# A change to a kernel

A Trainium2 kernel in Tile. Each change is traced through the code before it is run; then its result is given, and at the end why.

## The inputs

From the reference program:

~~~python
D_MODEL = 1024
BATCH = 1
SEQ = 1024
DEPTH = 1
CHUNK = 64
N_BRANCH = 3
BRANCH_WIDTH = D_MODEL // 2
POOL_WINDOWS = (2, 4, 8, 16)
N_POOL_GROUPS = len(POOL_WINDOWS)
POOL_GROUP = BRANCH_WIDTH // N_POOL_GROUPS
CONV_K = 3
SB_HEAD_DIM = 64
SB_HEADS = BRANCH_WIDTH // SB_HEAD_DIM
Q_BLOCK = 128
RMS_EPS = 1e-6
IN_SIZES = (BRANCH_WIDTH,) * 10 + (N_BRANCH * D_MODEL,)
N_IN = sum(IN_SIZES)
kernel_name = "hybrid_pool_conv_stickbreak_block"
_drawn_inputs = setup_inputs
def setup_inputs(seed: int = 0) -> dict:
    key = jax.random.key(seed)
    ks = jax.random.split(key, 10)
    f32 = jnp.float32
    x = jax.random.normal(ks[0], (BATCH, SEQ, D_MODEL), f32)
    pre_norm_g = 1.0 + 0.05 * jax.random.normal(ks[1], (DEPTH, D_MODEL), f32)
    w_in = jax.random.normal(ks[2], (DEPTH, D_MODEL, N_IN), f32) * D_MODEL ** -0.5
    pool_w = jax.random.normal(ks[3], (DEPTH, N_POOL_GROUPS, POOL_GROUP, POOL_GROUP), f32) * POOL_GROUP ** -0.5
    pool_scale = 1.0 + 0.1 * jax.random.normal(ks[4], (DEPTH, BRANCH_WIDTH), f32)
    conv_w = jax.random.normal(ks[5], (DEPTH, CONV_K, BRANCH_WIDTH), f32) * CONV_K ** -0.5
    conv_b = 0.01 * jax.random.normal(ks[6], (DEPTH, BRANCH_WIDTH), f32)
    w_branch = jax.random.normal(ks[7], (DEPTH, N_BRANCH, BRANCH_WIDTH, D_MODEL), f32) * BRANCH_WIDTH ** -0.5
    w_out = jax.random.normal(ks[8], (DEPTH, D_MODEL, D_MODEL), f32) * D_MODEL ** -0.5
    post_norm_g = 1.0 + 0.05 * jax.random.normal(ks[9], (DEPTH, D_MODEL), f32)
    return {"x": x, "pre_norm_g": pre_norm_g, "w_in": w_in, "pool_w": pool_w,
            "pool_scale": pool_scale, "conv_w": conv_w, "conv_b": conv_b,
            "w_branch": w_branch, "w_out": w_out, "post_norm_g": post_norm_g}
def setup_inputs(seed=0):
    import zlib
    import numpy as np
    out = dict(_drawn_inputs(seed))
    spreads = {}
    factors = {'conv_b': 8.0}
    for name, (base, spread) in spreads.items():
        noise = np.random.default_rng([zlib.crc32(name.encode()), seed]).standard_normal(out[name].shape)
        drawn = base * np.exp(spread * noise) if base else spread * noise
        out[name] = __import__('jax').numpy.asarray(drawn.astype(out[name].dtype))
    for name, factor in factors.items():
        out[name] = (out[name] * factor).astype(out[name].dtype)
    return out
~~~

## The kernel

This version passes the check below.

~~~python
from contextlib import ExitStack
import concourse.bass as bass
import concourse.tile as tile
from concourse import mybir
from concourse.masks import make_identity
from concourse._compat import with_exitstack
F32 = mybir.dt.float32
F32R = mybir.dt.float32r
AF = mybir.ActivationFunctionType
ALU = mybir.AluOpType
PSUM = bass.MemoryType.PSUM
P = 128
D = 1024
S = 1024
KB = D // P
HALF = 512
BW = 512
NB = BW // P
EPS = 1e-6
MASKED = -2.0 ** 60
WINDOWS = (2, 4, 8, 16)
PAD = 16
(POOL_V, POOL_G, CONV_X, CONV_GB, CONV_GC, CONV_G, SB_Q, SB_K, SB_V, SB_G, MERGE) = (4 * i for i in range(11))
HALVES = (slice(0, HALF), slice(HALF, S))
TOP, BOT = slice(0, 64), slice(64, P)
def f32(ap):
    return ap.bitcast(F32)
@with_exitstack
def hybrid_block_kernel(ctx, tc, x, g_pre, w_in, pool_w, pool_scale, conv_w, conv_b, w_branch, w_out, g_post, out):
    nc = tc.nc
    op = lambda name, bufs, **kw: ctx.enter_context(tc.tile_pool(name=name, bufs=bufs, **kw))
    const = op("const", 1)
    ps_g = op("ps_g", 3, space=PSUM)
    wraw = op("wraw", 3, side="right")
    wsp = op("wsp", 3)
    bigp = op("big", KB)
    def h_tiles(name):
        return [[bigp.tile([P, 4, HALF], F32R, tag="big", name=f"{name}{kh}_{t}") for t in range(2)] for kh in range(2)]
    hh, hl = h_tiles("hh"), h_tiles("hl")
    def block_halves(blocks):
        return [w_in[b, kh] for b in blocks for kh in range(2)]
    order = []
    for blocks in ([SB_K, SB_V], [SB_V + 1, SB_K + 1, SB_Q + 1], [SB_V + 2, SB_K + 2, SB_Q + 2],
                   [SB_G, SB_V + 3, SB_K + 3, SB_Q + 3], [SB_G + 1, SB_G + 2, SB_G + 3]):
        order += block_halves(blocks)
    ready = []
    def split(raw, hi, lo, eng):
        nc.scalar.copy(hi, raw)
        eng.tensor_tensor(out=lo, in0=raw, in1=f32(hi), op=ALU.subtract)
    def weight(raw, eng):
        hi = wsp.tile([P, HALF], F32R, tag="hi", name="w_hi")
        lo = wsp.tile([P, HALF], F32R, tag="lo", name="w_lo")
        split(raw, hi, lo, eng)
        return hi, lo
    def loaded(src, eng):
        raw = wraw.tile([P, HALF], F32, tag="raw", name="w_raw")
        nc.sync.dma_start(raw, src)
        return weight(raw, eng)
    def stationary():
        for n, src in enumerate(order):
            yield loaded(src, nc.vector if n < 4 else nc.gpsimd)
        first = plan[0][1]
        for kh in range(2):
            yield loaded(w_in[first[0], kh], nc.gpsimd)
        for d in range(KB):
            yield loaded(w_branch[2 * KB + d], nc.vector)
        for what, n in plan:
            if what == "branch":
                yield loaded(w_branch[n], nc.gpsimd)
            else:
                yield from pair_parts(n, n is first)
    source = stationary()
    def next_w(ahead=2):
        while len(ready) < 1 + ahead:
            got = next(source, None)
            if got is None:
                break
            ready.append(got)
        return ready.pop(0)
    plan = [("pair", (POOL_G + g, POOL_V + g)) for g in range(NB)]
    for c in range(NB):
        plan += [("pair", (CONV_X + c, CONV_GC + c)), ("pair", (CONV_GB + c, CONV_G + c))]
    for b in (2, 0, 1):
        for d in range(0, KB, 2):
            plan.append(("pair", (MERGE + b * KB + d, MERGE + b * KB + d + 1)))
            if b == 0 or b == 1 and d < 4:
                plan += [("branch", b * KB + d), ("branch", b * KB + d + 1)]
    plan += [("branch", KB + d) for d in range(4, KB)]
    held = {}
    def pair_parts(pair, first):
        a = {}
        for key, n, kh in (("11", pair[0], 0), ("21", pair[1], 0), ("22", pair[1], 1), ("12", pair[0], 1)):
            a[key] = held["raw"].tile([P, HALF], F32, tag="raw", name="s_raw")
            nc.sync.dma_start(a[key], w_in[n, kh])
        def total(a, b, how):
            o = held["sum"].tile([P, HALF], F32, tag="s", name="s")
            nc.vector.tensor_tensor(out=o, in0=a, in1=b, op=how)
            return o
        if not first:
            yield weight(a["11"], nc.gpsimd)
        s1 = total(a["21"], a["22"], ALU.add)
        s2 = total(s1, a["11"], ALU.subtract)
        yield weight(s2, nc.vector if first else nc.gpsimd)
        if not first:
            yield weight(a["12"], nc.gpsimd)
        yield weight(total(a["11"], a["21"], ALU.subtract), nc.gpsimd)
        yield weight(s1, nc.gpsimd)
        yield weight(a["22"], nc.gpsimd)
        yield weight(total(a["12"], s2, ALU.subtract), nc.gpsimd)
    expo = const.tile([P, 4], F32, name="expo")
    nc.gpsimd.memset(expo, -0.5)
    warm = const.tile([P, 1], F32, name="warm")
    nc.scalar.activation(warm, expo[:, 0:1], AF.Sigmoid)
    ident = const.tile([P, P], F32, name="ident")
    make_identity(nc, ident)
    ones = const.tile([P, 1], F32, name="ones")
    nc.gpsimd.memset(ones, 1.0)
    zeros = const.tile([P, 1], mybir.dt.bfloat16, name="zeros")
    ident_r = const.tile([P, P], F32R, name="ident_r")
    mask_r = const.tile([P, P], F32R, name="mask_r")
    pscale_sb = const.tile([P, NB], F32, name="pscale_sb")
    convw_sb = const.tile([P, NB, 3], F32, name="convw_sb")
    convb_sb = const.tile([P, NB], F32, name="convb_sb")
    rcnt = const.tile([P, 4, PAD], F32, name="rcnt")
    cnt = const.tile([P, PAD], F32, name="cnt")
    def load_small():
        nc.vector.memset(zeros, 0.0)
        nc.scalar.copy(ident_r, ident)
        future = wraw.tile([P, HALF], F32, tag="raw", name="future")[:, 0:P]
        nc.vector.memset(future, 0.0)
        nc.gpsimd.affine_select(out=future, in_=future, pattern=[[-1, P]], compare_op=ALU.is_gt, fill=MASKED, base=0,
                                channel_multiplier=1)
        nc.scalar.copy(mask_r, future)
        nc.sync.dma_start(pscale_sb, pool_scale)
        nc.sync.dma_start(convw_sb, conv_w)
        nc.sync.dma_start(convb_sb, conv_b)
        for t in range(PAD):
            nc.gpsimd.memset(cnt[:, t:t + 1], float(t + 1))
        for gi, w in enumerate(WINDOWS):
            nc.vector.tensor_scalar(out=rcnt[:, gi, :], in0=cnt, scalar1=float(w), scalar2=None, op0=ALU.min)
            nc.vector.reciprocal(out=rcnt[:, gi, :], in_=rcnt[:, gi, :])
    def half_block(ps, ws, t):
        n = 0
        for k in range(KB):
            hi, lo = ws[k // 4]
            a = slice(k % 4 * P, (k % 4 + 1) * P)
            for l, r in ((hi, hh), (hi, hl), (lo, hh)):
                nc.tensor.matmul(ps, l[:, a], r[k // 4][t][:, k % 4, :], start=(n == 0), stop=(n == 3 * KB - 1))
                n += 1
            yield k
    def block(post):
        ws = [next_w(), next_w()]
        for t in range(2):
            ps = ps_g.tile([P, HALF], F32, tag="g", name="g_ps")
            for k in half_block(ps, ws, t):
                if k == KB - 1:
                    post(t, ps)
                yield
    def run(gen):
        for _ in gen:
            pass
    def evict(o, ps, t):
        if t == 0:
            nc.scalar.copy(o, ps)
        else:
            nc.vector.tensor_copy(o, ps)
    def copy_into(o):
        return lambda t, ps: evict(o[:, HALVES[t]], ps, t)
    y_sb = []
    ysb_stack = ExitStack()
    ysb_pool = ysb_stack.enter_context(tc.tile_pool(name="ysb", bufs=4, side="right"))
    qk_stack = ExitStack()
    qkp = qk_stack.enter_context(tc.tile_pool(name="qk", bufs=3))
    def tmp_tile():
        return qkp.tile([P, S], F32, tag="tmp", name="tmp", bufs=2)
    ops = {}
    def part(tag, name, **kw):
        return qkp.tile([P, S], F32R, tag=tag, name=name, **kw)
    def sub(o, a, b):
        nc.vector.tensor_tensor(out=o, in0=a, in1=f32(b), op=ALU.subtract)
    def k_parts(p):
        def post(t, ps):
            ts = HALVES[t]
            if t == 0:
                ops["k", p] = [(part("k", "khi"), part("kl", "klo", bufs=3)) for _ in range(2)]
            for side, other, (hi, lo) in zip((TOP, BOT), (BOT, TOP), ops["k", p]):
                nc.scalar.copy(hi[side, ts], ps[side, :])
                sub(lo[side, ts], ps[side, :], hi[side, ts])
                nc.scalar.copy(hi[other, ts], ps[side, :])
                nc.scalar.copy(lo[other, ts], f32(lo[side, ts]))
        return post
    def q_parts(p):
        def post(t, ps):
            ts = HALVES[t]
            if t == 0:
                ops["q", p] = [part("q", "qa"), part("q", "qb")]
            for side, other, q in zip((TOP, BOT), (BOT, TOP), ops["q", p]):
                nc.scalar.copy(q[side, ts], ps[side, :])
                sub(q[other, ts], ps[side, :], q[side, ts])
        return post
    with tc.tile_pool(name="xp", bufs=1) as xp, tc.tile_pool(name="ps_s", bufs=2, space=PSUM) as ps_s:
        g_bc = xp.tile([P, D], F32, tag="g", name="g_bc")
        nc.scalar.dma_start(g_bc, g_pre.broadcast_to([P, D]))
        xns = []
        def normed(i):
            xt = xp.tile([P, D], F32, tag="xt", name="xt", bufs=8)
            nc.sync.dma_start(xt, x[i * P:(i + 1) * P, :])
            junk = xp.tile([P, D], F32, tag="junk", name="junk")
            ssq = xp.tile([P, 1], F32, tag="ssq", name="ssq", bufs=4)
            nc.scalar.activation(junk, xt, AF.Square, accum_out=ssq)
            var = xp.tile([P, 1], F32, tag="var", name="var", bufs=4)
            nc.vector.tensor_scalar(out=var, in0=ssq, scalar1=1.0 / D, scalar2=EPS, op0=ALU.mult, op1=ALU.add)
            r = xp.tile([P, 1], F32, tag="rstd", name="rstd", bufs=4)
            nc.gpsimd.tensor_tensor(out=r, in0=var, in1=expo[:, 0:1], op=ALU.pow)
            nc.vector.scalar_tensor_tensor(out=xt, in0=xt, scalar=r, in1=g_bc, op0=ALU.mult, op1=ALU.mult)
            xns.append(xt)
        def transposed(i):
            ts = slice(i % 4 * P, (i % 4 + 1) * P)
            for kh in range(2):
                tp = ps_s.tile([P, 4, P], F32, tag="xtp", name="xtp", bufs=4)
                for j in range(4):
                    k = 4 * kh + j
                    nc.tensor.transpose(tp[:, j, :], xns[i][:, k * P:(k + 1) * P], ident)
                hi, lo = hh[kh][i // 4][:, :, ts], hl[kh][i // 4][:, :, ts]
                nc.scalar.copy(hi, tp)
                nc.vector.tensor_tensor(out=lo, in0=tp, in1=f32(hi), op=ALU.subtract)
        for i in range(4):
            normed(i)
        first_w = [next_w(0), next_w(0)]
        for i in range(4):
            transposed(i)
        for i in range(4, 8):
            normed(i)
        q_w = qkp.tile([P, 2, S], F32R, tag="vc", name="q_w", bufs=1)
        second_w = []
        for kh, ks in enumerate(HALVES):
            raw = wraw.tile([P, HALF], F32, tag="raw", name="w_raw")
            nc.sync.dma_start(raw, w_in[SB_Q, kh])
            split(raw, q_w[:, 0, ks], q_w[:, 1, ks], nc.gpsimd)
            second_w.append((q_w[:, 0, ks], q_w[:, 1, ks]))
        blocks = list(zip((first_w, second_w), (k_parts(0), q_parts(0))))
        for t in range(2):
            for ws, post in blocks:
                ps = ps_g.tile([P, HALF], F32, tag="g", name="g_ps")
                run(half_block(ps, ws, t))
                if t == 0 and post is blocks[0][1]:
                    for i in range(4, 8):
                        transposed(i)
                post(t, ps)
    load_small()
    def silu_block(s):
        def post(t, ps):
            nc.scalar.activation(s[:, HALVES[t]], ps, AF.Sigmoid)
            nc.vector.tensor_tensor(out=s[:, HALVES[t]], in0=ps, in1=s[:, HALVES[t]], op=ALU.mult)
        return block(post)
    with tc.tile_pool(name="wt", bufs=3) as wtp, \
            tc.tile_pool(name="au", bufs=3) as au, tc.tile_pool(name="ps_z", bufs=2, space=PSUM) as ps_z, \
            tc.tile_pool(name="ps_w", bufs=2, space=PSUM) as ps_w, \
            tc.tile_pool(name="ps_o", bufs=1, space=PSUM) as ps_o:
        def k_block(p):
            yield from block(k_parts(p))
        def q_block(p):
            yield from block(q_parts(p))
        def v_block(p):
            t = tmp_tile()
            yield from block(copy_into(t))
            ops["vt", p] = t
            if p == 0:
                v_split(0)
        def v_split(p):
            t = ops["vt", p]
            vc = qkp.tile([P, KB, 2, P], F32R, tag="vc", name="vc", bufs=1)
            for b in range(2):
                tp = ps_w.tile([P, 4, 2, 64], F32, tag="tp", name="tp")
                for j in range(4):
                    tok = (4 * b + j) * P
                    nc.tensor.transpose(tp[:, j].rearrange("p a b -> p (a b)"), t[:, tok:tok + P], ident)
                js = slice(4 * b, 4 * b + 4)
                for s in range(2):
                    h_at, l_at = (TOP, BOT) if s == 0 else (BOT, TOP)
                    nc.scalar.copy(vc[:, js, s, h_at], tp[:, :, s, :])
                    sub(vc[:, js, s, l_at], tp[:, :, s, :], vc[:, js, s, h_at])
            ops["v", p] = vc
        def g_block(p):
            s = tmp_tile()
            yield from silu_block(s)
            ops["g", p] = s
            if p < 3:
                nc.gpsimd.tensor_tensor(out=y_sb[p], in0=y_sb[p], in1=s, op=ALU.mult)
        def fillers(p):
            gens = ([v_block(0), v_block(1), k_block(1), q_block(1)], [v_block(2), k_block(2), q_block(2)],
                    [g_block(0), v_block(3), k_block(3), q_block(3)], [g_block(1), g_block(2), g_block(3)])[p]
            for g in gens:
                yield from g
        def logits(p, s, i):
            n = (i + 1) * P
            q = ops["q", p][s]
            k, kl = ops["k", p][s]
            qs = slice(i * P, n)
            sp = au.tile([P, S], F32, tag="sp", name="sp", bufs=4)
            sn = au.tile([P, S], F32, tag="sn", name="sn", bufs=2)
            mid = (i + 1) // 2 * P if n > HALF else 0
            for c0, c1 in ((mid, n), (0, mid)):
                if c0 == c1:
                    continue
                w = c1 - c0
                z = ps_z.tile([P, HALF], F32, tag="z", name="z")
                nc.tensor.matmul(z[:, :w], q[:, qs], k[:, c0:c1], start=True, stop=False)
                if c1 == n:
                    nc.tensor.matmul(z[:, w - P:w], ident_r, mask_r, start=False, stop=False)
                nc.tensor.matmul(z[:, :w], q[:, qs], kl[:, c0:c1], start=False, stop=True)
                nc.scalar.activation(sn[:, c0:c1], z[:, :w], AF.Sigmoid, scale=-0.125)
                nc.scalar.activation(sp[:, c0:c1], z[:, :w], AF.Sigmoid, scale=0.125)
            rev = sn[:, 0:n][:, ::-1]
            nc.vector.tensor_tensor_scan(out=rev, data0=rev, data1=zeros.to_broadcast([P, n]), initial=1.0, op0=ALU.mult,
                                         op1=ALU.max)
            nc.gpsimd.tensor_tensor(out=sp[:, 0:n - 1], in0=sp[:, 0:n - 1], in1=sn[:, 1:n], op=ALU.mult)
            ops["w", p, s, i] = sp
        def transposes(p, s, i):
            sp = ops.pop(("w", p, s, i))
            key = ("wt", p, s, i // 2)
            wh, wl = ops.setdefault(key, ([], []))
            qsub = slice((i % 2) * P, (i % 2) * P + P)
            for c, j0 in enumerate(range(0, i + 1, 4)):
                j1 = min(i + 1, j0 + 4)
                m = j1 - j0
                if c >= len(wh):
                    wh.append(wtp.tile([P, 4, 2 * P], F32R, tag="wh", name="wh"))
                    wl.append(wtp.tile([P, 4, 2 * P], F32R, tag="wl", name="wl"))
                tp = ps_w.tile([P, 4, P], F32, tag="tp", name="tp")
                for j in range(j0, j1):
                    nc.tensor.transpose(tp[:, j - j0, :], sp[:, j * P:(j + 1) * P], ident)
                nc.scalar.copy(wh[c][:, 0:m, qsub], tp[:, 0:m, :])
                sub(wl[c][:, 0:m, qsub], tp[:, 0:m, :], wh[c][:, 0:m, qsub])
        def values(p, s, i):
            wh, wl = ops.pop(("wt", p, s, i // 2))
            vc = ops["v", p]
            rows, other = (BOT, TOP) if s else (TOP, BOT)
            if len(y_sb) <= p:
                y_sb.append(ysb_pool.tile([P, S], F32, tag="ysb", name="ysb"))
            o = ps_o.tile([P, 2 * P], F32, tag="o", name="o")
            for j in range(i + 1):
                cs = slice(0, 2 * P) if j < i else slice(P, 2 * P)
                for wt in (wl, wh):
                    nc.tensor.matmul(o[:, cs], vc[:, j, s, :], wt[j // 4][:, j % 4, cs],
                                     start=(j == 0 and wt is wl), stop=(j == i and wt is wh))
            low = au.tile([P, 2 * P], F32, tag="low", name="low", bufs=2)
            nc.scalar.copy(low[rows, :], o[other, :])
            nc.vector.tensor_tensor(out=y_sb[p][rows, (i - 1) * P:(i + 1) * P], in0=o[rows, :], in1=low[rows, :], op=ALU.add)
        steps = [(p, s, i) for p in range(4) for s in range(2) for i in range(KB)]
        LAG = 3
        AHEAD = 6
        fill = None
        for n in range(len(steps) + LAG + 1):
            if n < len(steps):
                p, s, i = steps[n]
                at = 8 * s + i
                if at == 0:
                    if fill is not None:
                        run(fill)
                    fill = fillers(p)
                    total = (64, 48, 64, 48)[p]
                    used = AHEAD
                    for _ in range(AHEAD):
                        next(fill, None)
                logits(p, s, i)
            else:
                at = 15
            if p == 3:
                done = total * (8 * s + i + 1 + max(0, n - len(steps) + 1)) // (16 + LAG)
            else:
                done = total * (at + 1) // 16
            quota = max(0, done - used)
            used += quota
            for _ in range(quota // 2):
                next(fill, None)
            if 0 <= n - LAG < len(steps):
                transposes(*steps[n - LAG])
            for _ in range(quota - quota // 2):
                next(fill, None)
            m = n - LAG - 1
            if m >= 0 and steps[m][2] % 2 == 1:
                values(*steps[m])
                if steps[m][1:] == (1, KB - 1) and steps[m][0] < 3:
                    v_split(steps[m][0] + 1)
        run(fill)
        for ts in HALVES:
            nc.vector.tensor_tensor(out=y_sb[3][:, ts], in0=y_sb[3][:, ts], in1=ops["g", 3][:, ts], op=ALU.mult)
    qk_stack.close()
    def pool_of(name, bufs, **kw):
        stack = ExitStack()
        return stack.enter_context(tc.tile_pool(name=name, bufs=bufs, reuse_waits="tile", **kw)), stack.close
    dram = op("dram", 1, space=bass.MemoryType.DRAM)
    def kept(name, n):
        return [dram.tile([P, S], F32, tag=f"{name}{i}", name=f"{name}{i}") for i in range(n)]
    proj_d, gp_d, gc_d, yp_d, yc_d = kept("proj", KB), kept("gp", KB), kept("gc", KB), kept("yp", NB), kept("yc", NB)
    def split_y(y, pool):
        hi = pool.tile([P, S], F32R, tag="yhi", name="yhi")
        lo = pool.tile([P, S], F32R, tag="ylo", name="ylo")
        split(y, hi, lo, nc.vector)
        return hi, lo
    def branch_proj(ys, weights, post, banks):
        whi, wlo = weights
        for t in range(2):
            pp = banks.tile([P, HALF], F32, tag="pp", name="pp")
            n = 0
            for k in range(NB):
                a = slice(k * P, (k + 1) * P)
                yh, yl = ys[k]
                for l, r in ((wlo, yh), (whi, yl), (whi, yh)):
                    nc.tensor.matmul(pp, l[:, a], r[:, HALVES[t]], start=(n == 0), stop=(n == 3 * NB - 1))
                    n += 1
            post(HALVES[t], pp)
    ps_p = op("ps_p", 3, space=PSUM)
    tpool = op("quarters", 6, reuse_waits="tile")
    (b11, b12), (b21, b22) = [[(hh[kh][t], hl[kh][t]) for t in range(2)] for kh in range(2)]
    def quarter(name):
        return tuple(tpool.tile([P, 4, HALF], F32R, tag="t", name=f"{name}{x}") for x in "hl")
    t1, t2, t3 = quarter("t1"), quarter("t2"), quarter("t3")
    t4 = b12
    ysp, close_ysp = pool_of("ysp", 4)
    stp, close_stp = pool_of("stp", 2)
    def build_quarters(j):
        def temp():
            return stp.tile([P, HALF], F32, tag="q", name="q", bufs=6)
        def whole(b):
            o = temp()
            nc.vector.tensor_tensor(out=o, in0=f32(b[0][:, j, :]), in1=f32(b[1][:, j, :]), op=ALU.add)
            return o
        def minus(a, b, q):
            o = temp()
            nc.vector.tensor_tensor(out=o, in0=a, in1=b, op=ALU.subtract)
            split(o, q[0][:, j, :], q[1][:, j, :], nc.vector)
            return o
        f12, f22 = whole(b12), whole(b22)
        d1 = minus(f12, whole(b11), t1)
        d2 = minus(f22, d1, t2)
        minus(f22, f12, t3)
        minus(whole(b21), d2, t4)
    def product(b):
        hi, lo = next_w()
        at_g = turn[0] % 5 < 3
        bank = ps_g.tile([P, HALF], F32, tag="g", name="g_ps") if at_g else held["q"].tile([P, HALF], F32, tag="q", name="q_ps")
        turn[0] += 1
        n = 0
        for j in range(4):
            a = slice(j * P, (j + 1) * P)
            for l, r in ((hi, b[0]), (hi, b[1]), (lo, b[0])):
                nc.tensor.matmul(bank, l[:, a], r[:, j, :], start=(n == 0), stop=(n == 11))
                n += 1
        return bank
    turn = [0]
    early = []
    early += [product(b11), product(b21)]
    y_parts = [split_y(y, ysp) for y in y_sb]
    ysb_stack.close()
    held["raw"] = op("sraw", 5, side="right", reuse_waits="tile")
    held["sum"] = op("ssum", 3, side="right", reuse_waits="tile")
    for d in range(KB):
        o = stp.tile([P, S], F32, tag="o", name="proj")
        branch_proj(y_parts, next_w(), lambda ts, pp: nc.scalar.copy(o[:, ts], pp), ps_p)
        nc.sync.dma_start(proj_d[d], o)
        if d % 2 == 0:
            build_quarters(d // 2)
    close_stp()
    close_ysp()
    gpool = op("gates", 4, side="right", reuse_waits="tile")
    tmps = op("tmps", 1, side="right", reuse_waits="tile")
    held["q"] = op("ps_q", 2, space=PSUM, reuse_waits="tile")
    def run_pair(fin0, fin1, mid=None):
        m1, u2, u3 = [tmps.tile([P, HALF], F32, tag=t, name=t) for t in ("m1", "u2", "u3")]
        p1, p2 = early or (product(b11), None)
        nc.scalar.copy(m1, p1)
        if p2 is not None:
            fin0(0, p2, m1)
            early.clear()
        added(u2, product(t2), m1)
        if p2 is None:
            fin0(0, product(b21), m1)
        added(u3, product(t3), u2)
        m5 = product(t1)
        added(u2, m5, u2)
        fin1(1, m5, u3)
        fin1(0, product(t4), u3)
        if mid is not None:
            mid()
        fin0(1, product(b22), u2)
    def added(o, ps, add):
        nc.vector.tensor_tensor(out=o, in0=ps, in1=add, op=ALU.add)
    def copy_fin(o):
        return lambda t, ps, add: added(o[:, HALVES[t]], ps, add)
    def gate_fin(g):
        def fin(t, ps, add):
            o = g[:, HALVES[t]]
            added(o, ps, add)
            nc.scalar.activation(o, o, AF.Sigmoid)
        return fin
    def summed(ps, add):
        u = gpool.tile([P, HALF], F32, tag="pr", name="u", bufs=2)
        added(u, ps, add)
        return u
    def silu_fin(s):
        def fin(t, ps, add):
            u = summed(ps, add)
            nc.scalar.activation(s[:, HALVES[t]], u, AF.Sigmoid)
            nc.vector.tensor_tensor(out=s[:, HALVES[t]], in0=u, in1=s[:, HALVES[t]], op=ALU.mult)
        return fin
    def times_fin(o):
        def fin(t, ps, add):
            u = summed(ps, add)
            nc.vector.tensor_tensor(out=o[:, HALVES[t]], in0=u, in1=o[:, HALVES[t]], op=ALU.mult)
        return fin
    def padded(pool, tag, bufs=1):
        return pool.tile([P, PAD + S], F32, tag=tag, name=tag, bufs=bufs)
    def conv_branch(pool, mid):
        for c in range(NB):
            xc = padded(pool, "pb2")[:, PAD:]
            z = padded(pool, "pb0")
            nc.vector.memset(z[:, 0:PAD], 0.0)
            run_pair(copy_fin(xc), copy_fin(z[:, PAD:]), mid if c == 0 else None)
            nc.vector.tensor_tensor(out=z[:, PAD:], in0=z[:, PAD:], in1=xc, op=ALU.mult)
            acc = padded(pool, "pb1")[:, PAD:]
            nc.vector.tensor_scalar(out=acc, in0=z[:, PAD - 2:PAD - 2 + S], scalar1=convw_sb[:, c, 0:1],
                                    scalar2=convb_sb[:, c:c + 1], op0=ALU.mult, op1=ALU.add)
            for j in (1, 2):
                nc.vector.scalar_tensor_tensor(out=acc, in0=z[:, PAD - 2 + j:PAD - 2 + j + S], scalar=convw_sb[:, c, j:j + 1],
                                               in1=acc, op0=ALU.mult, op1=ALU.add)
            s = gpool.tile([P, S], F32, tag="g", name="sig")
            run_pair(times_fin(acc), silu_fin(s))
            nc.vector.tensor_tensor(out=s, in0=acc, in1=s, op=ALU.mult)
            nc.sync.dma_start(yc_d[c], s)
    def pool_branch(pool):
        raw = wraw.tile([P, HALF], F32, tag="raw", name="pw")
        pw_hi = pool.tile([P, HALF], F32R, tag="pwh", name="pwh", bufs=1)
        pw_lo = pool.tile([P, HALF], F32R, tag="pwl", name="pwl", bufs=1)
        nc.sync.dma_start(raw, pool_w)
        split(raw, pw_hi, pw_lo, nc.vector)
        def mix(gi, s, ph, pl):
            a = slice(gi * P, (gi + 1) * P)
            for t in range(2):
                mx = ps_p.tile([P, HALF], F32, tag="pp", name="mx")
                for n, (l, r) in enumerate(((pw_lo, ph), (pw_hi, pl), (pw_hi, ph))):
                    nc.tensor.matmul(mx, l[:, a], r[:, HALVES[t]], start=(n == 0), stop=(n == 2))
                nc.vector.scalar_tensor_tensor(out=s[:, HALVES[t]], in0=mx, scalar=pscale_sb[:, gi:gi + 1],
                                               in1=s[:, HALVES[t]], op0=ALU.mult, op1=ALU.mult)
            nc.sync.dma_start(yp_d[gi], s)
        last = None
        for gi, w in enumerate(WINDOWS):
            v, nxt, spare = padded(pool, "v", 2), padded(pool, "pb1"), padded(pool, "pb2")
            cur = v
            for b_ in (v, nxt, spare):
                nc.vector.memset(b_[:, 0:PAD], 0.0)
            s = gpool.tile([P, S], F32, tag="g", name="sig")
            run_pair(silu_fin(s), copy_fin(v[:, PAD:]), last)
            sh = 1
            while sh < w:
                nc.vector.tensor_tensor(out=nxt[:, PAD:], in0=cur[:, PAD:], in1=cur[:, PAD - sh:PAD + S - sh], op=ALU.add)
                cur, nxt, spare = nxt, spare, nxt
                sh *= 2
            hd = pool.tile([P, PAD], F32, tag="phd", name="phd", bufs=1)
            nc.vector.tensor_tensor(out=hd, in0=cur[:, PAD:2 * PAD], in1=rcnt[:, gi, :], op=ALU.mult)
            nc.vector.scalar_tensor_tensor(out=nxt[:, PAD:], in0=cur[:, PAD:], scalar=1.0 / w, in1=v[:, PAD:],
                                           op0=ALU.mult, op1=ALU.subtract)
            nc.vector.tensor_tensor(out=nxt[:, PAD:2 * PAD], in0=hd, in1=v[:, PAD:2 * PAD], op=ALU.subtract)
            ph = gpool.tile([P, S], F32R, tag="g", name="ph")
            pl = gpool.tile([P, S], F32R, tag="g", name="pl")
            split(nxt[:, PAD:], ph, pl, nc.vector)
            last = lambda gi=gi, s=s, ph=ph, pl=pl: mix(gi, s, ph, pl)
        return last
    def gate_pair():
        gs = [gpool.tile([P, S], F32, tag="g", name="g") for _ in range(2)]
        run_pair(gate_fin(gs[0]), gate_fin(gs[1]))
        return gs
    def part_of(src, ts):
        o = gpool.tile([P, HALF], F32, tag="pr", name="pr", bufs=2)
        nc.sync.dma_start(o, src[:, ts])
        return o
    def parts_in_dram(d):
        return [part_of(proj_d[d], ts) for ts in HALVES]
    work, close_work = pool_of("work", 2)
    conv_branch(work, pool_branch(work))
    close_work()
    for d in range(0, KB, 2):
        prs = parts_in_dram(d)
        for i, g in enumerate(gate_pair()):
            for ts, pr in zip(HALVES, prs if i == 0 else parts_in_dram(d + 1)):
                nc.vector.tensor_tensor(out=g[:, ts], in0=g[:, ts], in1=pr, op=ALU.mult)
            nc.sync.dma_start(proj_d[d + i], g)
    ypp, close_ypp = pool_of("ypp", 4)
    def y_parts_of(srcs):
        parts = []
        for src in srcs:
            hi = ypp.tile([P, S], F32R, tag="yhi", name="yhi")
            lo = ypp.tile([P, S], F32R, tag="ylo", name="ylo")
            for ts in HALVES:
                split(part_of(src, ts), hi[:, ts], lo[:, ts], nc.vector)
            parts.append((hi, lo))
        return parts
    def merged(ys, d, g, prs, take):
        def post(ts, pp):
            nc.vector.tensor_tensor(out=g[:, ts], in0=pp, in1=g[:, ts], op=ALU.mult)
            nc.gpsimd.tensor_tensor(out=g[:, ts], in0=prs[0 if ts is HALVES[0] else 1], in1=g[:, ts], op=ALU.add)
            if take is not None:
                take(d, ts, g[:, ts])
        branch_proj(ys, next_w(), post, ps_p)
        if take is None:
            nc.sync.dma_start(proj_d[d], g)
    def gated(ys, pairs=KB // 2):
        for d in range(0, 2 * pairs, 2):
            prs = parts_in_dram(d)
            for i, g in enumerate(gate_pair()):
                merged(ys, d + i, g, prs if i == 0 else parts_in_dram(d + 1), None)
    m_parts = {}
    def take_merged(d, ts, m):
        if d not in m_parts:
            o = tpool.tile([P, 2, S], F32R, tag="t", name="m") if d < 4 else bigp.tile([P, 2, S], F32R, tag="big", name="m")
            m_parts[d] = (o[:, 0, :], o[:, 1, :])
        split(m, m_parts[d][0][:, ts], m_parts[d][1][:, ts], nc.vector)
    def out_weight(o, d, es):
        raw = wraw.tile([P, HALF], F32, tag="raw", name="wo_raw")
        nc.sync.dma_start(raw, w_out[d, :, es])
        split(raw, o[:, 0, :], o[:, 1, :], nc.gpsimd)
        return o[:, 0, :], o[:, 1, :]
    wo = ([], [])
    def taken_back():
        back = tpool.tile([P, 2, S], F32, tag="t", name="back")
        for d in range(KB):
            if d < 4:
                m = back[:, d % 2, :]
                nc.sync.dma_start(m, proj_d[d])
                take_merged(d, slice(0, S), m)
            if d % 2 == 0:
                o = bigp.tile([P, 4, HALF], F32R, tag="big", name="oh")
            wo[0].append(out_weight(o[:, d % 2 * 2:d % 2 * 2 + 2, :], d, HALVES[0]))
            yield d
    coming_back = taken_back()
    waiting = []
    def take(*merged_half):
        waiting.append(merged_half)
        if len(waiting) > 1:
            take_merged(*waiting.pop(0))
        next(coming_back, None)
    gated(y_parts_of(yp_d))
    y_conv = y_parts_of(yc_d)
    gated(y_conv, 2)
    gs = gate_pair() + gate_pair()
    next(coming_back)
    for d in range(4, KB):
        merged(y_conv, d, gs[d - 4], parts_in_dram(d), take)
    take_merged(*waiting.pop(0))
    for _ in coming_back:
        pass
    close_ypp()
    wo1p = op("wo1", KB, reuse_waits="tile")
    fin = op("fin", 1, reuse_waits="tile")
    late = tpool.tile([P, 2, S], F32, tag="t", name="late")
    gpost_sb, junk = late[:, 0, :], late[:, 1, 0:HALF]
    nc.sync.dma_start(gpost_sb, g_post.broadcast_to([P, D]))
    for d in range(KB):
        wo[1].append(out_weight(wo1p.tile([P, 2, HALF], F32R, tag="wo", name="wo"), d, HALVES[1]))
    def out_products(i, ps, ds, h, es):
        a = slice(i * P, (i + 1) * P)
        for d in ds:
            (mh, ml), (oh, ol) = m_parts[d], wo[h][d]
            for n, (l, r) in enumerate(((ml, oh), (mh, ol), (mh, oh))):
                nc.tensor.matmul(ps, l[:, a], r[:, es], start=(d == 0 and n == 0), stop=(d == KB - 1 and n == 2))
    turn = [0]
    def out_bank():
        turn[0] += 1
        return (ps_g.tile([P, HALF], F32, tag="g", name="o_ps") if turn[0] % 2
                else ps_p.tile([P, HALF], F32, tag="pp", name="o_ps"))
    def square(ps, var):
        ssq = fin.tile([P, 1], F32, tag="ssq", name="ssq", bufs=4)
        nc.scalar.activation(junk[:, 0:ps.shape[-1]], ps, AF.Square, accum_out=ssq)
        o = fin.tile([P, 1], F32, tag="var", name="var", bufs=S // P + 4)
        if var is None:
            nc.vector.tensor_scalar(out=o, in0=ssq, scalar1=1.0 / D, scalar2=EPS, op0=ALU.mult, op1=ALU.add)
        else:
            nc.vector.scalar_tensor_tensor(out=o, in0=ssq, scalar=1.0 / D, in1=var, op0=ALU.mult, op1=ALU.add)
        return o
    def scaled(ps, o, es):
        nc.vector.tensor_tensor(out=o, in0=ps, in1=gpost_sb[:, es], op=ALU.mult)
    kept_o, kept_var = [], []
    def first_half(i, ps):
        kept_var.append(square(ps, None))
        o = (held["raw"].tile([P, HALF], F32, tag="raw", name="o0") if i < 5
             else held["sum"].tile([P, HALF], F32, tag="s", name="o0"))
        scaled(ps, o, HALVES[0])
        kept_o.append(o)
    n_tok = S // P
    ahead = [ps_g.tile([P, HALF], F32, tag="g", name="o_ps") for _ in range(3)]
    for ds in (range(KB - 1), range(KB - 1, KB)):
        for i in range(3):
            out_products(i, ahead[i], ds, 0, slice(0, HALF))
    for i in range(n_tok):
        if i < 3:
            ps = ahead[i]
        else:
            ps = out_bank()
            out_products(i, ps, range(KB), 0, slice(0, HALF))
        first_half(i, ps)
    for i in range(n_tok):
        a = slice(i * P, (i + 1) * P)
        xr = gpool.tile([P, D], F32, tag="g", name="xr")
        nc.sync.dma_start(xr, x[a, :])
        o1 = gpool.tile([P, HALF], F32, tag="pr", name="o1", bufs=2)
        var = kept_var[i]
        pieces = (slice(0, HALF),) if i < n_tok - 1 else (slice(0, 256), slice(256, HALF))
        for es in pieces:
            ps = out_bank()[:, 0:es.stop - es.start]
            out_products(i, ps, range(KB), 1, es)
            var = square(ps, var)
            scaled(ps, o1[:, es], slice(HALF + es.start, HALF + es.stop))
        r = fin.tile([P, 1], F32, tag="rstd", name="rstd", bufs=2)
        nc.gpsimd.tensor_tensor(out=r, in0=var, in1=expo[:, 0:1], op=ALU.pow)
        for o, es in [(kept_o[i], HALVES[0])] + [(o1[:, es], slice(HALF + es.start, HALF + es.stop)) for es in pieces]:
            nc.vector.scalar_tensor_tensor(out=o, in0=o, scalar=r, in1=xr[:, es], op0=ALU.mult, op1=ALU.add)
            nc.sync.dma_start(out[a, es], o)
_INS = ["x", "pre_norm_g", "w_in", "pool_w", "pool_scale", "conv_w", "conv_b", "w_branch", "w_out", "post_norm_g"]
_OUTS = [((S, D), "float32")]
def kernel(**inputs):
    import numpy as _np
    import concourse.bacc as _bacc
    import concourse.tile as _tile
    from concourse import mybir as _mybir
    from concourse.bass_utils import run_bass_kernel_spmd as _run
    x = _np.asarray(inputs["x"]).reshape(S, D)
    v = {"x": x}
    v.update((name, _np.asarray(inputs[name])) for name in _INS[1:])
    rows = lambda a, n: a.reshape(n, P).T
    v["pre_norm_g"] = v["pre_norm_g"].reshape(1, D)
    nb = v["w_in"].shape[-1] // P
    v["w_in"] = v["w_in"].reshape(2, 4, P, nb, P).transpose(3, 0, 2, 1, 4).reshape(nb, 2, P, HALF)
    v["pool_w"] = v["pool_w"].reshape(NB, P, P).transpose(1, 0, 2).reshape(P, HALF)
    v["pool_scale"] = rows(v["pool_scale"], NB)
    v["conv_w"] = v["conv_w"].reshape(3, NB, P).transpose(2, 1, 0)
    v["conv_b"] = rows(v["conv_b"], NB)
    v["w_branch"] = v["w_branch"].reshape(3, NB, P, KB, P).transpose(0, 3, 2, 1, 4).reshape(3 * KB, P, HALF)
    v["w_out"] = v["w_out"].reshape(KB, P, D)
    v["post_norm_g"] = v["post_norm_g"].reshape(1, D)
    nc = _bacc.Bacc("TRN2", target_bir_lowering=False, num_devices=1)
    arrays, args = {}, []
    for name in v:
        a = _np.ascontiguousarray(v[name])
        arrays[f"in_{name}_dram"] = a
        args.append(nc.dram_tensor(f"in_{name}_dram", a.shape, _mybir.dt.from_np(a.dtype), kind="ExternalInput").ap())
    for i, (shape, dtype) in enumerate(_OUTS):
        dt = _mybir.dt.from_np(_np.dtype(dtype))
        args.append(nc.dram_tensor(f"out_{i}_dram", shape, dt, kind="ExternalOutput").ap())
    with _tile.TileContext(nc) as tc:
        hybrid_block_kernel(tc, *args)
    r = _run(nc, [arrays], core_ids=[0])
    return _np.asarray(r.results[0]["out_0_dram"]).reshape(1, S, D)
~~~

## The check

Each version is built for the chip and then run in the instruction-level simulator with its race detector on. The run must end, and the outputs must be finite and agree with the reference within bounds. A version can fail by a data race, a semaphore race, a deadlock, NaN or inf, wrong values, a read of memory that it has not written, or a refusal by the build. The simulator fills memory that was never written with NaN and refuses most reads of bytes that still belong to an earlier tile. Tile gives a tile its slot at its first write; tiles of one tag take their slots in the order in which the code first writes them, while other ready work may be reordered; a deadlock over slots is found when the kernel is built. The race detector takes semaphore waits and drains, with what follows from them, as order. Queue order serves between TensorE's matmuls and transposes, except in the row-tile case below; on another engine it does not order a compute instruction's write after an earlier compute instruction's read, whatever the distance. It also counts as data races, when nothing orders them, two engines on one PSUM bank and 32-partition quadrant, reads included; two matmuls from different row tiles of one tiling mode into one bank and quadrant; and two Pool instructions in which different Q7 cores both read or both write the same 16 partitions, the cores being counted from each operand's start partition. A wait on an engine's compute instruction covers its earlier compute instructions. Most reads of SBUF or PSUM bytes last written under another tensor's name are refused, padding included.

## Change 1, to the kernel above

~~~diff
--- before.py
+++ after.py
@@ -58,7 +58,7 @@
         return weight(raw, eng)
     def stationary():
         for n, src in enumerate(order):
-            yield loaded(src, nc.vector if n < 4 else nc.gpsimd)
+            yield loaded(src, nc.vector if 2 <= n < 4 else nc.gpsimd)
         first = plan[0][1]
         for kh in range(2):
             yield loaded(w_in[first[0], kh], nc.gpsimd)
@@ -139,13 +139,13 @@
         for gi, w in enumerate(WINDOWS):
             nc.vector.tensor_scalar(out=rcnt[:, gi, :], in0=cnt, scalar1=float(w), scalar2=None, op0=ALU.min)
             nc.vector.reciprocal(out=rcnt[:, gi, :], in_=rcnt[:, gi, :])
-    def half_block(ps, ws, t):
+    def half_block(ps, ws, t, cols=slice(0, HALF)):
         n = 0
         for k in range(KB):
             hi, lo = ws[k // 4]
             a = slice(k % 4 * P, (k % 4 + 1) * P)
             for l, r in ((hi, hh), (hi, hl), (lo, hh)):
-                nc.tensor.matmul(ps, l[:, a], r[k // 4][t][:, k % 4, :], start=(n == 0), stop=(n == 3 * KB - 1))
+                nc.tensor.matmul(ps[:, cols], l[:, a], r[k // 4][t][:, k % 4, cols], start=(n == 0), stop=(n == 3 * KB - 1))
                 n += 1
             yield k
     def block(post):
@@ -200,11 +200,13 @@
         return post
     with tc.tile_pool(name="xp", bufs=1) as xp, tc.tile_pool(name="ps_s", bufs=2, space=PSUM) as ps_s:
         g_bc = xp.tile([P, D], F32, tag="g", name="g_bc")
-        nc.scalar.dma_start(g_bc, g_pre.broadcast_to([P, D]))
         xns = []
-        def normed(i):
+        def load(i):
             xt = xp.tile([P, D], F32, tag="xt", name="xt", bufs=8)
             nc.sync.dma_start(xt, x[i * P:(i + 1) * P, :])
+            xns.append(xt)
+        def normed(i):
+            xt = xns[i]
             junk = xp.tile([P, D], F32, tag="junk", name="junk")
             ssq = xp.tile([P, 1], F32, tag="ssq", name="ssq", bufs=4)
             nc.scalar.activation(junk, xt, AF.Square, accum_out=ssq)
@@ -213,7 +215,6 @@
             r = xp.tile([P, 1], F32, tag="rstd", name="rstd", bufs=4)
             nc.gpsimd.tensor_tensor(out=r, in0=var, in1=expo[:, 0:1], op=ALU.pow)
             nc.vector.scalar_tensor_tensor(out=xt, in0=xt, scalar=r, in1=g_bc, op0=ALU.mult, op1=ALU.mult)
-            xns.append(xt)
         def transposed(i):
             ts = slice(i % 4 * P, (i % 4 + 1) * P)
             for kh in range(2):
@@ -224,29 +225,44 @@
                 hi, lo = hh[kh][i // 4][:, :, ts], hl[kh][i // 4][:, :, ts]
                 nc.scalar.copy(hi, tp)
                 nc.vector.tensor_tensor(out=lo, in0=tp, in1=f32(hi), op=ALU.subtract)
-        for i in range(4):
+        def q_weights():
+            for kh, ks in enumerate(HALVES):
+                raw = wraw.tile([P, HALF], F32, tag="raw", name="w_raw")
+                nc.sync.dma_start(raw, w_in[SB_Q, kh])
+                split(raw, q_w[:, 0, ks], q_w[:, 1, ks], nc.gpsimd)
+                yield q_w[:, 0, ks], q_w[:, 1, ks]
+        load(0)
+        load(1)
+        nc.sync.dma_start(g_bc, g_pre.broadcast_to([P, D]))
+        normed(0)
+        normed(1)
+        first_w = [next_w(0), next_w(0)]
+        load(2)
+        load(3)
+        transposed(0)
+        normed(2)
+        q_w = qkp.tile([P, 2, S], F32R, tag="vc", name="q_w", bufs=1)
+        second_w = list(q_weights())
+        transposed(1)
+        normed(3)
+        k_post, q_post = k_parts(0), q_parts(0)
+        k_ps, q_ps = [ps_g.tile([P, HALF], F32, tag="g", name="g_ps") for _ in range(2)]
+        run(half_block(k_ps, first_w, 0, slice(0, 256)))
+        transposed(2)
+        run(half_block(q_ps, second_w, 0, slice(0, 256)))
+        transposed(3)
+        for i in range(4, 8):
+            load(i)
             normed(i)
-        first_w = [next_w(0), next_w(0)]
-        for i in range(4):
-            transposed(i)
-        for i in range(4, 8):
-            normed(i)
-        q_w = qkp.tile([P, 2, S], F32R, tag="vc", name="q_w", bufs=1)
-        second_w = []
-        for kh, ks in enumerate(HALVES):
-            raw = wraw.tile([P, HALF], F32, tag="raw", name="w_raw")
-            nc.sync.dma_start(raw, w_in[SB_Q, kh])
-            split(raw, q_w[:, 0, ks], q_w[:, 1, ks], nc.gpsimd)
-            second_w.append((q_w[:, 0, ks], q_w[:, 1, ks]))
-        blocks = list(zip((first_w, second_w), (k_parts(0), q_parts(0))))
-        for t in range(2):
-            for ws, post in blocks:
-                ps = ps_g.tile([P, HALF], F32, tag="g", name="g_ps")
-                run(half_block(ps, ws, t))
-                if t == 0 and post is blocks[0][1]:
-                    for i in range(4, 8):
-                        transposed(i)
-                post(t, ps)
+        for i, (ps, ws, post) in enumerate(((k_ps, first_w, k_post), (q_ps, second_w, q_post))):
+            for n in half_block(ps, ws, 0, slice(256, HALF)):
+                if i == 1 and n % 2 == 1:
+                    transposed(4 + n // 2)
+            post(0, ps)
+        for ws, post in ((first_w, k_post), (second_w, q_post)):
+            ps = ps_g.tile([P, HALF], F32, tag="g", name="g_ps")
+            run(half_block(ps, ws, 1))
+            post(1, ps)
     load_small()
     def silu_block(s):
         def post(t, ps):
@@ -592,14 +608,16 @@
         for src in srcs:
             hi = ypp.tile([P, S], F32R, tag="yhi", name="yhi")
             lo = ypp.tile([P, S], F32R, tag="ylo", name="ylo")
-            for ts in HALVES:
-                split(part_of(src, ts), hi[:, ts], lo[:, ts], nc.vector)
+            y = gpool.tile([P, S], F32, tag="g", name="y")
+            nc.sync.dma_start(y, src)
+            split(y, hi, lo, nc.vector)
             parts.append((hi, lo))
         return parts
     def merged(ys, d, g, prs, take):
         def post(ts, pp):
             nc.vector.tensor_tensor(out=g[:, ts], in0=pp, in1=g[:, ts], op=ALU.mult)
-            nc.gpsimd.tensor_tensor(out=g[:, ts], in0=prs[0 if ts is HALVES[0] else 1], in1=g[:, ts], op=ALU.add)
+            adder = nc.gpsimd if take is None else nc.vector
+            adder.tensor_tensor(out=g[:, ts], in0=prs[0 if ts is HALVES[0] else 1], in1=g[:, ts], op=ALU.add)
             if take is not None:
                 take(d, ts, g[:, ts])
         branch_proj(ys, next_w(), post, ps_p)
@@ -656,8 +674,6 @@
     late = tpool.tile([P, 2, S], F32, tag="t", name="late")
     gpost_sb, junk = late[:, 0, :], late[:, 1, 0:HALF]
     nc.sync.dma_start(gpost_sb, g_post.broadcast_to([P, D]))
-    for d in range(KB):
-        wo[1].append(out_weight(wo1p.tile([P, 2, HALF], F32R, tag="wo", name="wo"), d, HALVES[1]))
     def out_products(i, ps, ds, h, es):
         a = slice(i * P, (i + 1) * P)
         for d in ds:
@@ -667,7 +683,7 @@
     turn = [0]
     def out_bank():
         turn[0] += 1
-        return (ps_g.tile([P, HALF], F32, tag="g", name="o_ps") if turn[0] % 2
+        return (ps_g.tile([P, HALF], F32, tag="g", name="o_ps") if turn[0] > 3 and turn[0] % 2 == 0
                 else ps_p.tile([P, HALF], F32, tag="pp", name="o_ps"))
     def square(ps, var):
         ssq = fin.tile([P, 1], F32, tag="ssq", name="ssq", bufs=4)
@@ -699,6 +715,7 @@
             ps = out_bank()
             out_products(i, ps, range(KB), 0, slice(0, HALF))
         first_half(i, ps)
+        wo[1].append(out_weight(wo1p.tile([P, 2, HALF], F32R, tag="wo", name="wo"), i, HALVES[1]))
     for i in range(n_tok):
         a = slice(i * P, (i + 1) * P)
         xr = gpool.tile([P, D], F32, tag="g", name="xr")
~~~

### Trace

1. The hunks in the diff's order.
 - `stationary`: the first two weights have their low half made on GpSimd instead of VectorE (tags raw, hi, lo).
 - `half_block`: new `cols`, applied to the PSUM output and to the moving operand.
 - The `xp` block: `normed` is split into `load` and `normed`; the `g_bc` DMA moves from the scalar queue to sync; `q_weights` becomes a generator; `k_ps` and `q_ps` are each filled in two column halves; transposes 4 to 7 are interleaved.
 - `y_parts_of`: one [P, S] tile of gpool tag "g" replaces two "pr" tiles.
 - `merged`: the add runs on VectorE when `take` is given.
 - The `wo[1]` loads move into the first output loop.
 - `out_bank`: a different choice between ps_g and ps_p.

2. First weights. `eng.tensor_tensor(out=lo, in0=raw, in1=f32(hi), ...)` on GpSimd has SBUF operands only, all starting at partition 0, so each Q7 core keeps its own 16 partitions. `hi` comes from `nc.scalar.copy`, and Tile adds the wait. Weights 2 and 3 stay on VectorE. Legal.

3. Do the loads feed the right tiles? `load(i)` calls run in the order 0, 1, 2, 3, 4..7, so `xns[i]` is tile i. Tag xt has 8 slots for 8 tiles, so no slot is reused. `normed(0)` reads `g_bc`, whose DMA is written before it. `transposed(0)` follows `normed(0)`, `transposed(1)` follows `normed(1)`, `transposed(2)` follows `normed(2)`, and `transposed(3)` follows `normed(3)`. Tiles 4 to 7 are loaded and normed before any `transposed(4 + n // 2)`. Every read has its writer ahead of it.

4. Names and slots in that block. `q_w` is assigned before `list(q_weights())` runs the generator body. Its shape [P, 2, 1024] takes 8 KiB per partition in tag vc, which has one buffer; the vc tile [P, 8, 2, 128] is the same size. Raw tiles come in the order w0, w1, q0, q1 over 3 slots; q1 takes w0's slot once w0's copy and subtraction are done, and neither needs q1. `first_w` holds two of the three hi and lo slots, as `block` does later. No cycle.

5. Is each hh/hl column written before the products read it? `transposed(i)` writes `ts = slice(i % 4 * P, ...)`: columns 0:128 for i=0 and 128:256 for i=1. `run(half_block(k_ps, first_w, 0, slice(0, 256)))` stands after `transposed(1)` and reads 0:256 of t=0 for all k from 0 to 7; `transposed` fills both kh. The second pass reads 256:512, written by `transposed(2)` and `transposed(3)`, both earlier. For t=1, the q loop runs n = 0..7, and the odd n values 1, 3, 5, 7 give 4, 5, 6, 7, so all four columns exist before `half_block(ps, ws, 1)`. Complete.

6. Two accumulation groups share one bank. Group A on `k_ps[:, 0:256]` runs n=0 (start) through n=23 (stop). Group B on columns 256:512 starts later. Does B's start harm A? The Trainium skill's PSUM page says a first matmul clears the written bits of the whole 2 KiB bank while the data stays, and that the damage falls on a group still open. A has had all 24 matmuls by then, since `run` drains its generator first and TensorE matmuls complete in program order. B's 24 matmuls accumulate on bits set by B's own n=0. For `q_ps`, A likewise ends before B. The transposes mixed into q's B group at n = 1, 3, 5, 7 write xtp banks of ps_s, never `q_ps`. The sums are the full 24 terms per column, in the old order. Disjoint columns and closed groups remove the doubt.

7. Banks there: ps_g 3 plus xtp 4 make 7 of 8. `k_ps` and `q_ps` take two ps_g slots; the t=1 k tile takes the third; the t=1 q tile takes `k_ps`'s slot, released by `k_post(0, ...)`, which is issued earlier and depends on nothing later. `post(0, ps)` comes after both halves, so the evacuation finds all 512 columns written. `ops["k", 0]` is created at t=0, before the t=1 call. The remaining question is evacuation against matmul in one bank: the t=0 posts read only after B's stop, and no matmul goes to that bank again until release.

8. `y_parts_of`: `nc.sync.dma_start(y, src)` reads a whole [P, S] DRAM tile that `mix` or `conv_branch` wrote whole. `split(y, hi, lo, nc.vector)` writes F32R tiles, shapes equal. Tag g has 4 slots of [P, S], so no growth. Can it lock? For yc_d, hi and lo need slots of the yp parts, freed by the matmuls of `gated(y_parts_of(yp_d))`. The gates those use were first written before any new y. At most four y tiles stand waiting while all earlier g tiles are finished by earlier work. The later `gate_pair() + gate_pair()` takes four g slots after `gated(y_conv, 2)`, whose matmuls already need the splits, so the y tiles get released. Closed.

9. `merged`: on VectorE the add has `prs[...]` and `g[:, ts]`, both SBUF at partition 0, the output in place on identical addresses. It follows a VectorE multiply into the same bytes; the dependency is tracked by Tile. `take` reads g afterwards. Legal and ordered.

10. `wo[1]`: n_tok = 8 = KB, so i = 0..7 appends d = 0..7, es = HALVES[1]. The first loop's `out_products(..., 0, ...)` reads `wo[0]` only; the first use of `wo[1]` is h=1 in the second loop, after all 8 appends. wo1 has 8 slots, so none is reused. The raw tiles are freed by their own splits; the o0 tiles live in other pools (sraw, ssum).

11. `out_bank` by hand. `ahead` holds 3 ps_g slots. i=3,4,5 are turns 1,2,3: ps_p, three slots. i=6 is turn 4: ps_g, the slot of `ahead[0]`, whose `first_half(0)` was issued at i=0. i=7 is turn 5: ps_p, the slot of i=3, already evacuated by `first_half(3)`. The second loop makes 9 calls, turns 6 to 14, alternating; each bank is read by `square` and `scaled` before its reuse. No wait points forward, and ps_g 3, ps_p 3, ps_q 2 still fill 8 banks.

12. Weighing: no access was found without its writer, no slot cycle and no illegal operand. The riskiest new access is the second start in `k_ps` and `q_ps` while columns 0:256 hold finished sums; it is closed by `run(half_block(k_ps, first_w, 0, slice(0, 256)))` and its q twin ending their groups first, with data untouched by the clear. The forecast is a run that ends with values in bounds.

Verdict before the run: it passes the check (chance of passing: 91 in 100).

### Result

The version passed the check.

## Why change 1 passed

A near version read memory that it had not written, or went out of bounds:

~~~text
RuntimeError: Attempt to read data for sbuf tensor g_bc_109 (id: 26) accessed memory that's uninitialized
~~~

From that version to this one:

~~~diff
--- before.py
+++ after.py
@@ -202,9 +202,10 @@
         g_bc = xp.tile([P, D], F32, tag="g", name="g_bc")
         xns = []
-        def normed(i):
+        def load(i):
             xt = xp.tile([P, D], F32, tag="xt", name="xt", bufs=8)
             nc.sync.dma_start(xt, x[i * P:(i + 1) * P, :])
-            if i == 1:
-                nc.sync.dma_start(g_bc, g_pre.broadcast_to([P, D]))
+            xns.append(xt)
+        def normed(i):
+            xt = xns[i]
             junk = xp.tile([P, D], F32, tag="junk", name="junk")
             ssq = xp.tile([P, 1], F32, tag="ssq", name="ssq", bufs=4)
@@ -215,5 +216,4 @@
             nc.gpsimd.tensor_tensor(out=r, in0=var, in1=expo[:, 0:1], op=ALU.pow)
             nc.vector.scalar_tensor_tensor(out=xt, in0=xt, scalar=r, in1=g_bc, op0=ALU.mult, op1=ALU.mult)
-            xns.append(xt)
         def transposed(i):
             ts = slice(i % 4 * P, (i % 4 + 1) * P)
@@ -232,7 +232,12 @@
                 split(raw, q_w[:, 0, ks], q_w[:, 1, ks], nc.gpsimd)
                 yield q_w[:, 0, ks], q_w[:, 1, ks]
+        load(0)
+        load(1)
+        nc.sync.dma_start(g_bc, g_pre.broadcast_to([P, D]))
         normed(0)
         normed(1)
         first_w = [next_w(0), next_w(0)]
+        load(2)
+        load(3)
         transposed(0)
         normed(2)
@@ -248,4 +253,5 @@
         transposed(3)
         for i in range(4, 8):
+            load(i)
             normed(i)
         for i, (ps, ws, post) in enumerate(((k_ps, first_w, k_post), (q_ps, second_w, q_post))):
~~~

The change moves the `g_bc` load off the scalar queue and in among the x loads, so it could most easily have broken at its first reader. That reader is the `scalar_tensor_tensor` in `normed(0)`, with `in1=g_bc`. In this version `nc.sync.dma_start(g_bc, g_pre.broadcast_to([P, D]))` is written after `load(1)` and before `normed(0)`, so Tile sees the write first and makes the reader wait for it.

The near version put that DMA inside `normed`, under `if i == 1:`. All of `normed(0)`, its read of `g_bc` included, was therefore traced before any write of the tile. The message names this: a read of `g_bc_109` that "accessed memory that's uninitialized". It does not name the instruction, but `normed(0)` is the only reader traced ahead of the DMA. The deciding rule comes from the code and the message: a tile's read needs its writer earlier in traced order for Tile to make it wait, and no wait that Tile adds can supply a write that is traced later.

The two-part fill of `k_ps` and `q_ps` also holds. The skill page on PSUM says a starting matmul clears the bank's bits and leaves its data. Columns 0:256 have had all 24 matmuls before the group on 256:512 starts.

On a chip. No chip run of this version is shown, and a pass in the simulator leaves that open.

The trace in hindsight. The forecast was right. Step 3 decided it: it places the `g_bc` DMA before `normed(0)`, exactly what the near version lacked. Step 12 ranks the second start in one bank as the riskiest access, and step 6 closes that soundly. The recounts agree: 24 matmuls per column group, transposes 4 to 7 at n = 1, 3, 5, 7, 8 KiB for `q_w`, 7 banks in the first block, and 9 `out_bank` calls with turns 6 to 14. The pass settles the slot doubts of steps 4, 7, 8 and 11.

To carry over. When a change moves a constant tile's load into or between the calls of a helper, check that the load is written ahead of the helper's first call that reads the tile, not merely ahead of a later one.
